# A change to a kernel

A Trainium2 kernel in raw Bass. Each change is traced through the code before it is run; then its result is given, and at the end why.

## The inputs

From the reference program:

~~~python
D_MODEL = 2048
BATCH = 1
SEQ = 256
DEPTH = 2
CTX_LEN = 256
GRID_W = 64
D_MIX = D_MODEL
ATT_WIDTH = D_MIX // 2
POOL_WIDTH = D_MIX // 4
CONV_WIDTH = D_MIX - ATT_WIDTH - POOL_WIDTH
ATT_HEADS = 8
ATT_HD = ATT_WIDTH // (2 * ATT_HEADS)
ATT_VD = 2 * ATT_HD
POOL_WINDOWS = (2, 4, 8, 16)
POOL_GROUPS = len(POOL_WINDOWS)
POOL_GD = POOL_WIDTH // POOL_GROUPS
CONV_K = 31
Q_BLOCK = 128
ROPE_BASE = 10000.0
EPS = 1e-6
SPLITS = (ATT_WIDTH, 2 * ATT_WIDTH, 3 * ATT_WIDTH, 4 * ATT_WIDTH,
          4 * ATT_WIDTH + POOL_WIDTH, 4 * ATT_WIDTH + 2 * POOL_WIDTH,
          4 * ATT_WIDTH + 2 * POOL_WIDTH + CONV_WIDTH,
          4 * ATT_WIDTH + 2 * POOL_WIDTH + 2 * CONV_WIDTH)
N_IN = 4 * ATT_WIDTH + 2 * POOL_WIDTH + 3 * CONV_WIDTH
DEPTH_2 = 1
HEAD_DIM = 128
N_ATTN_HEADS = 8
ATTN_WIDTH = N_ATTN_HEADS * HEAD_DIM
MOBA_BLOCK = 256
MOBA_TOPK = 3
Q_CHUNK = 32
ROPE_THETA = 10000.0
SSM_WIDTH = D_MODEL // 2
SSM_GROUP = 16
SSM_GROUPS = SSM_WIDTH // SSM_GROUP
def setup_inputs(seed=0):
    out = dict(first_inputs(seed))
    for name, value in second_inputs(seed + 1).items():
        if name != "x":
            out[name + "_2"] = value
    return out
def setup_inputs(seed=0):
    import zlib
    import numpy as np
    out = dict(_drawn_inputs(seed))
    spreads = {}
    factors = {'b_mod': 2.831,
     'norm_g': 3.64,
     'lambda_q1': 8.0,
     'lambda_k1': 8.0,
     'lambda_q2': 8.0,
     'lambda_k2': 8.0,
     'subln_g': 8.0,
     'pool_scale': 8.0,
     'b_dw': 8.0,
     'conv_ln_g': 8.0,
     'conv_ln_b': 8.0,
     'b_mod_2': 6.239,
     'norm1_g_2': 8.0,
     'q_norm_g_2': 8.0,
     'k_norm_g_2': 8.0,
     'ssm_lambda_re_2': 64.0,
     'ssm_lambda_im_2': 64.0,
     'ssm_log_dt_2': 64.0,
     'ssm_b_re_2': 64.0,
     'ssm_b_im_2': 64.0,
     'ssm_c_re_2': 64.0,
     'ssm_c_im_2': 64.0,
     'b_glu_2': 64.0,
     'norm2_g_2': 8.0,
     'conv_b_2': 33.16}
    for name, (base, spread) in spreads.items():
        noise = np.random.default_rng([zlib.crc32(name.encode()), seed]).standard_normal(out[name].shape)
        drawn = base * np.exp(spread * noise) if base else spread * noise
        out[name] = jnp.asarray(drawn.astype(out[name].dtype))
    for name, factor in factors.items():
        out[name] = (out[name] * factor).astype(out[name].dtype)
    return out
~~~

## The kernel

This version passes the check below. Parts that the changes do not touch are left out, as marked.

~~~python
import math
from contextlib import ExitStack
import numpy as np
import concourse.bass as bass
from concourse import mybir
P = 128
D = 2048
KT = D // P
T = 256
# ... lines 10 to 15 stand in the diff
SPECIAL = 2
FFN = 44
# ... lines 18 to 24 stand in the diff
    ("eps", 1), ("half_pi", 1),
]:
    VEC[_name] = (_at, _cols)
    _at += _cols
NVEC = _at
def feature_columns(v):
    return v.reshape(-1, P).T
def tiles_of(w):
    kt, nt = w.shape[0] // P, w.shape[1] // P
    return w.reshape(kt, P, nt, P).transpose(2, 1, 0, 3).reshape(nt, P, kt * P)
# ... lines 35 to 37 left out
def lay_out(a):
# ... lines 39 to 45 left out
    for l in range(2):
        out[f"w_in{l}"] = tiles_of(a["w_in"][l])[order]
        out[f"w_out{l}"] = tiles_of(a["w_out"][l])
        small = np.zeros((SPECIAL, P, UNIT), f)
# ... lines 50 to 56 stand in the diff
    out["w_abr"] = pairs_of(a["w_attn_br_2"][0])
    out["w_sbr"] = pairs_of(a["w_ssm_br_2"][0])
    out["w_out2"] = tiles_of(a["w_out_2"][0])
    up = tiles_of(a["w_up_2"][0])
    out["w_up"] = np.stack([up[:FFN], up[FFN:]], 1).reshape(2 * FFN, P, UNIT)
    down = a["w_down_2"][0].reshape(FFN, P, KT, P).transpose(2, 1, 0, 3)
    down = np.concatenate([down, np.zeros((KT, P, 48 - FFN, P), f)], 2)
    out["w_down"] = down.reshape(KT, P, 3, UNIT).transpose(0, 2, 1, 3).reshape(3 * KT, P, UNIT)
    vec = np.zeros((P, NVEC), f)
# ... lines 66 to 72 stand in the diff
                      ("q_g", "q_norm_g_2"), ("k_g", "k_norm_g_2"), ("b_glu", "b_glu_2"), ("norm2_g", "norm2_g_2"),
                      ("d_skip", "ssm_d_2")]:
        put(name, feature_columns(a[key]))
    put("w_dw", a["w_dw"].reshape(2, 31, 4, P).transpose(3, 0, 2, 1).reshape(P, -1))
# ... lines 77 to 84 left out
    half = np.arange(64, dtype=f)
# ... lines 86 to 119 left out
    pos = np.where(((m % 64) < 32)[:, None], (t // 64)[None, :], (t % 64)[None, :]).astype(f)
    ang = (pos * freq[m % 16][:, None]).astype(f)
    out["const"] = np.concatenate([eye, np.ones((P, P), f), rot1, rot2, mask, np.cos(ang), np.sin(ang)], 1).astype(f)
    cnt = np.stack([np.minimum(t + h, T) - np.maximum(t - h, 0) for h in (1, 2, 4, 8)])
# ... lines 124 to 130 stand in the diff
class Steps:
    def __init__(self, eng, sem):
        self.eng, self.sem, self.at, self.turn = eng, sem, 0, 0
    def mark(self, ins):
        ins.then_inc(self.sem, 1)
        self.at += 1
    def wait(self, back=0):
        self.eng.wait_ge(self.sem, self.at - back + self.turn)
    def loop(self, i, per_turn, start=0):
        self.turn, self.first, self.per_turn = (i - start) * per_turn, self.at, per_turn
    def end(self, turns):
        assert self.at - self.first == self.per_turn, (self.at - self.first, self.per_turn)
        self.at, self.turn = self.first + turns * self.per_turn, 0
def build(nc, dram, out):
# ... lines 145 to 148 left out
    ds = bass.ds
    def at(kib, name, shape, dt=f32):
        if kib:
            with nc.sbuf_tensor(f"skip_{name}", [P, int(kib * KB)], f32):
                with nc.sbuf_tensor(name, shape, dt) as t:
                    return t
# ... lines 155 to 160 stand in the diff
    H2H = at(0, "h2_high", [P, KT, T], f32r)
    H2L = at(16, "h2_low", [P, KT, T], f32r)
# ... lines 163 to 169 left out
    FH = at(32, "ffn_high", [P, FFN, T], f32r)
    FL = at(76, "ffn_low", [P, FFN, T], f32r)
    FT = at(120, "ffn_space", [P, 8, T])
    R2 = at(64, "region2", [P, 12288])
    GSH = at(72, "gelu_high", [P, 8, T], f32r)
    GSL = at(80, "gelu_low", [P, 8, T], f32r)
    R3 = at(112, "region3", [P, 8192])
    RAW = [at(144 + 8 * s, f"raw{s}", [P, UNIT]) for s in range(2)]
    WH = [at(160 + 8 * s, f"w_high{s}", [P, UNIT], f32r) for s in range(2)]
    WL = [at(176 + 8 * s, f"w_low{s}", [P, UNIT], f32r) for s in range(2)]
# ... lines 180 to 185 left out
    VE, CO, MODF, RCNT, GAIN, LAM = (small[n] for n in ("vec", "const", "mod", "rcount", "gain", "lam"))
    MX, NB, SM, RC, SS, RR, SG = (small[n] for n in ("mx", "nb", "sums", "rc", "ss", "rr", "sg"))
    MOD = MODF[:].rearrange("p (n c) -> p n c", c=3)
    IDENT, ONES, ROT1, ROT2, MASK = (CO[:, P * i:P * (i + 1)] for i in range(5))
# ... lines 190 to 195 stand in the diff
        return VE[:, VEC[name][0] + n:VEC[name][0] + n + cols]
    def vec_at(name, n):
        return VE[:, ds(VEC[name][0] + n, 1)]
    def tile(view, n):
        return view[:, ds(n, 1), :].rearrange("p a t -> p (a t)")
    BANK = [ctx.enter_context(nc.psum_tensor(f"bank{i}", [P, T2], f32)) for i in range(8)]
    L, AUX = BANK[:4], BANK[4:]
# ... lines 203 to 211 left out
    GATE_A = R2[:, 8192:12288].rearrange("p (n t) -> p n t", t=T)
    GATE_S = R3[:, 0:4096].rearrange("p (n t) -> p n t", t=T)
    U2, Q2, K2, V2 = (R2[:, 2048 * i:2048 * (i + 1)].rearrange("p (n t) -> p n t", t=T) for i in range(4))
# ... lines 215 to 241 left out
    def sem(name):
        if name not in sems:
            sems[name] = ctx.enter_context(nc.semaphore(name))
        return sems[name]
# ... lines 246 to 252 stand in the diff
              ("w_in2", 0, 64), ("w_glu", 0, 4), ("w_abr", 0, 8), ("w_sbr", 0, 8), ("w_out2", 0, 16),
              ("w_up", 0, 88), ("w_down", 0, 48)]
    UNITS = sum(n for _, _, n in STREAM)
    U_IN, U_SMALL, U_INB, U_OUT = [0, 70], [36, 106], [38, 108], [54, 124]
    U_IN2, U_GLU, U_ABR, U_SBR, U_OUT2, U_UP, U_DOWN = 140, 204, 208, 216, 224, 240, 328
# ... lines 258 to 260 left out
    def evacuated(eng, tiles):
        for b in range(4):
            eng.wait_ge(bank_free[b], 1 + tiles // 4)
# ... lines 264 to 278 left out
    def _(sp):
        sp.dma_start(VE[:], dram["vec"]).then_inc(sem("vec_in"), 16)
# ... lines 281 to 294 stand in the diff
            if u0 == 0:
                for s in range(2):
                    sp.dma_start(RAW[s][:], w[0, s]).then_inc(raw_in[s], 16)
# ... lines 298 to 304 stand in the diff
                two(i)
        u = 0
        for name, first, n in STREAM:
            if name == "w_in2":
                stream(name, 0, 8, u)
                w = dram["w_in2"].rearrange("(i s) p n -> i s p n", s=2)
# ... lines 311 to 317 stand in the diff
                    sp.dma_start(BST, dram["ssm_b"][ds(j + 1, 1)].rearrange("a p n -> (a p) n")).then_inc(sem("b_in"), 16)
                    sp.wait_ge(sem("ssm_w"), j + 1)
                    sp.dma_start(CST, dram["ssm_c"][ds(j + 1, 1)].rearrange("a p n -> (a p) n")).then_inc(sem("c_in"), 16)
# ... lines 321 to 323 left out
        for c in range(4):
            for s in range(2):
                sp.wait_ge(bank_free[s], 1 + T_DOWN // 4 + 2 * (c + 1))
            sp.dma_start(out[:, 4 * c:4 * c + 4, :], RES[:, 4 * c:4 * c + 4, :]).then_inc(sem("stored"), 16)
# ... lines 328 to 355 stand in the diff
                    .then_inc(sem("n_squsd"), 1)
        def product(bank, slot, blocks, k0, hi, lo, t0, n, first, last):
            for j, b in enumerate(blocks):
                h, l = (r[:, k0 + j, t0:t0 + n] for r in (hi, lo))
                w = slice(P * b, P * (b + 1))
                nc.tensor.matmul(bank[:, 0:n], WH[slot][:, w], h, start=first and j == 0, stop=False)
# ... lines 362 to 374 stand in the diff
            pe.wait_ge(sem("cv_conv"), l + 1)
            for c in range(4):
# ... lines 377 to 383 stand in the diff
                    pe.wait_ge(sem("cv_pooled"), 4 * l + g - 1)
# ... lines 385 to 396 stand in the diff
                    pe.wait_ge(sem("cv_pw"), 4 * l + n - 1)
                for c in range(4):
                    for half, wt in enumerate((WH[1], WL[1])):
# ... lines 400 to 406 stand in the diff
            jobs = JOBS[l]
# ... lines 408 to 475 left out
        for l in range(2):
            w = T2 if l == 0 else T
            t0 = T2 - w
# ... lines 479 to 507 left out
            last.then_inc(sem("ssm_b"), 1)
        def outputs(j, a):
# ... lines 510 to 516 left out
            last.then_inc(sem("ssm_c"), 1)
# ... lines 518 to 522 left out
        with pe.Fori(0, 7) as j:
            step_start(j)
            for a in range(4):
# ... lines 526 to 534 stand in the diff
            inputs(7, a)
# ... lines 536 to 539 left out
        with pe.Fori(0, 4) as i:
            for e in range(2):
# ... lines 542 to 544 left out
                nc.tensor.matmul(BANK[5][:, 0:T2], ONES, v["SQ"], start=True, stop=True).then_inc(sem("a2_ssum"), 1)
# ... lines 546 to 562 left out
            for g in range(4):
# ... lines 564 to 573 left out
                for c in range(nk // P):
                    last = nc.tensor.matmul(BANK[3][:, P * qt:P * (qt + 1)], v["VT"][e][:, P * c:P * (c + 1)],
                                            v["AT"][g % 2][:, P * c:P * (c + 1)], start=c == 0, stop=c == nk // P - 1)
                last.then_inc(sem("a2_pv"), 1)
# ... lines 578 to 589 stand in the diff
        pair_tiles(U_ABR, T_ABR, 8, YAH, YAL)
        pe.wait_ge(sem("ys_lo"), 4)
        pair_tiles(U_SBR, T_SBR, 8, YSH, YSL)
# ... lines 593 to 595 left out
        pe.wait_ge(sem("n_hl"), 16 * S_AT["b2"] + 2 + KT)
        tiles(U_UP, T_UP, 2 * FFN, H2H, H2L, 0, T)
        pe.wait_ge(sem("ffn_lo"), FFN)
# ... lines 599 to 609 stand in the diff
        def run(out, in_, func, bias=None, scale=None, accum=None):
            kw = {}
            if bias is not None:
                kw["bias"] = bias
            if scale is not None:
                kw["scale"] = scale
# ... lines 616 to 626 stand in the diff
                    act.wait_ge(sem("n_squsd"), 16 * N_AT[name] + 2 * i + s + 1)
                    run(as_src(NT_[:, s, 0:n], src), src(2 * i + s), ACT.Square).then_inc(sem("n_sq"), 1)
            act.wait_ge(sem("n_squsd"), 16 * N_AT[name] + 2 + KT)
            run(NT_[:, 6, 0:n], AUX[0][:, 0:n], ACT.Sqrt, bias=vec("eps"), scale=1.0 / D).then_inc(sem("n_std"), 1)
            act.wait_ge(sem("n_gain"), N_AT[name] + 1)
            with act.Fori(0, KT // 2) as i:
                for s in range(2):
# ... lines 634 to 640 left out
                    for j, (t0, shift, col) in enumerate(halves):
                        last = run(NT_[:, 4 + s, t0:t0 + T], NT_[:, 2 + s, t0:t0 + T], ACT.Identity,
                                   bias=MODF[:, ds(3 * k + 3 * shift + col, 1)], scale=GAIN[:, ds(2 * k + j, 1)])
                    last.then_inc(sem("n_hf"), 1)
                    act.wait_ge(sem("n_hf"), 16 * N_AT[name] + k + 3)
                    hi = HH if n == T2 else H2H
                    run(tile(hi, k), NT_[:, 4 + s, 0:n], ACT.Copy).then_inc(sem("n_hh"), 1)
# ... lines 648 to 661 stand in the diff
            J = len(jobs)
            QS, KS, VS, VT, PP, AA, AT, OC, TR, SD = att_views(l)
            with act.Fori(0, 4) as i:
                for e in range(2):
# ... lines 666 to 670 left out
                    run(VS[e], tile(v, h), ACT.Copy).then_inc(sem(nm + "_vs"), 1)
                for e in range(2):
                    act.wait_ge(sem(nm + "_vtr"), 2 * i + e + 1)
                    run(VT[e], BANK[5][:, 0:T2], ACT.Copy).then_inc(sem(nm + "_vt"), 1)
                def exps(g):
# ... lines 676 to 678 left out
                    for c in range(2):
                        last = run(PP[b][c][:, 0:nk], BANK[2 * b + c][:, 0:nk], ACT.Exp, bias=NB[:, 2 * b + c:2 * b + c + 1],
                                   scale=0.125, accum=SM[:, 2 * b + c:2 * b + c + 1])
# ... lines 682 to 708 left out
        def small(l):
# ... lines 710 to 714 left out
            run(up[:, 0, :], AUX[1][:, 0:w], ACT.Sqrt, bias=vec("eps"), scale=1.0 / 512).then_inc(sem("cv_std"), 1)
            act.wait_ge(sem("cv_nrm"), l + 1)
            for c in range(4):
# ... lines 718 to 739 stand in the diff
            else:
# ... lines 741 to 757 left out
                act.dma_start(R2[:, 0:8192], dram["xin"]).then_inc(sem("x_in"), 16)
# ... lines 759 to 766 left out
        act.dma_start(POSI, dram["positions"].broadcast_to([P, T])).then_inc(sem("pos_in"), 16)
        act.dma_start(STEPS, dram["steps"].broadcast_to([P, T])).then_inc(sem("steps_in"), 16)
        act.dma_start(BST, dram["ssm_b"][0]).then_inc(sem("b_in"), 16)
        act.dma_start(CST, dram["ssm_c"][0]).then_inc(sem("c_in"), 16)
# ... lines 771 to 783 left out
        def tables(q, slot, i=None):
# ... lines 785 to 788 left out
            own.wait()
            run(CTAB[:, sl], RN, ACT.Sin, bias=vec("half_pi"), scale=-2 * math.pi).then_inc(sem("tables"), 1)
        def stage_u(j):
            act.wait_ge(sem("ssm_b"), 1 + 4 * j)
            run(US, tile(U2, j), ACT.Copy).then_inc(sem("us_ready"), 1)
        evacuated(act, T_IN2 + 8)
        for j0, j1, func, dst in ((0, 3, ACT.Copy, QKV2), (3, 5, ACT.Sigmoid, GATE_A), (5, 7, ACT.Sigmoid, GATE_S)):
            with act.Fori(j0, j1) as j:
                own.loop(j, 4, j0)
                stage_u(j)
                for a in range(4):
# ... lines 800 to 808 stand in the diff
            tables(28 + a, a % 2)
        act.wait_ge(sem("gelu_in"), 1)
        run(US8, US8, ACT.Sigmoid, scale=2 * math.sqrt(2 / math.pi)).then_inc(sem("gelu_sig"), 1)
        v = att2_views()
        act.wait_ge(sem("gelu_g"), 1)
        with act.Fori(0, 4) as i:
# ... lines 815 to 828 left out
            def exps2(g):
                nk = JOBS2[g % 2][1]
                act.wait_ge(sem("a2_nb"), 4 * i + g + 1)
                run(v["PP"][g % 2][:, 0:nk], v["SS_"][g % 2][:, 0:nk], ACT.Exp, bias=NB[:, g % 2:g % 2 + 1],
                    accum=SM[:, g % 2:g % 2 + 1]).then_inc(sem("a2_exp"), 1)
            exps2(0)
            exps2(1)
            for g in range(4):
                nk = JOBS2[g % 2][1]
                act.wait_ge(sem("a2_tr"), 4 * i + g + 1)
                run(v["AT"][g % 2][:, 0:nk], BANK[2][:, 0:nk], ACT.Copy).then_inc(sem("a2_at"), 1)
                if g + 2 < 4:
                    exps2(g + 2)
                if g % 2 == 1:
                    act.wait_ge(sem("a2_pv"), 1 + 4 * i + g + 1)
                    run(tile(YAH, 2 * i + g // 2), BANK[3][:, 0:T], ACT.Copy).then_inc(sem("a2_yh"), 1)
        own.end(4)
# ... lines 846 to 857 stand in the diff
        highs(U_ABR, 16)
        with act.Fori(0, KT) as k:
            act.wait_ge(sem("m_sum"), k + 1)
            run(tile(MH, k), tile(GATE_A, k), ACT.Copy).then_inc(sem("m_hi"), 1)
        highs(U_OUT2, 16)
        act.wait_ge(sem("res3"), 16)
        norm("b2", src_res, T, [(0, 144, 2)])
# ... lines 865 to 875 stand in the diff
                    act.wait_ge(sem("ffn_prod"), 2 * i + m + 1)
# ... lines 877 to 887 stand in the diff
        own = Steps(dve, sem("dve_own"))
        def mul(o_, a, b):
            return V.tensor_tensor(o_, a, b, ALU.mult)
# ... lines 891 to 894 left out
        def seq(ins):
            own.mark(ins)
            own.wait()
        def norm(name, src, n, halves=(), gname=None, g0=0, final=False):
            hi, lo = (HH, HL) if n == T2 else (H2H, H2L)
            for j, (scale, col) in enumerate(halves):
                gain = GAIN[:].rearrange("p (k j) -> p k j", j=2)[:, :, j]
                last = V.scalar_tensor_tensor(gain, MOD[:, scale:scale + KT, col], 1.0, vec(gname, g0, KT), ALU.add, ALU.mult)
# ... lines 903 to 918 left out
        def small(l):
# ... lines 920 to 944 left out
            for off in [o_ for h in range(8) for o_ in (-1 - h, h + 1)][:15]:
                groups = [g for g in range(4) if -(1 << g) <= off < (1 << g)]
                for g in groups:
                    a, b = max(0, -off), min(T, T - off)
                    acc = st(y[:, g, :])[:, :, a:b]
                    own.wait(len(groups) - 1)
                    own.mark(add(acc, acc, st(up[:, g, :])[:, :, a + off:b + off]))
            own.wait()
# ... lines 953 to 956 left out
            own.wait()
            sub(y[:, 0:4, :], y[:, 0:4, :], up).then_inc(sem("cv_pool"), 1)
            dve.wait_ge(sem("cv_sum"), l + 1)
            for c in range(4):
                last = V.scalar_tensor_tensor(y[:, 4 + c, :], AUX[0][:, 0:w], -1.0 / 512, y[:, 4 + c, :], ALU.mult, ALU.add)
# ... lines 962 to 968 stand in the diff
            seq(V.reciprocal(up[:, 1, :], up[:, 0, :]))
            for c in range(4):
# ... lines 971 to 977 stand in the diff
            nm, jobs = f"at{l}", JOBS[l]
# ... lines 979 to 1040 left out
                gated(1)
            own.end(4)
# ... lines 1043 to 1062 stand in the diff
        for l in range(2):
            own.mark(V.scalar_tensor_tensor(LAM[:, l:l + 1], LAM[:, 5 + 2 * l:6 + 2 * l], -LAM_INIT[l],
                                            LAM[:, 4 + 2 * l:5 + 2 * l], ALU.add, ALU.subtract))
        dve.wait_ge(sem("const_in"), 16)
        for l in range(2):
# ... lines 1068 to 1076 left out
            if l == 0:
                dve.wait_ge(sem("x_in"), 32)
# ... lines 1079 to 1085 stand in the diff
                        V.scalar_tensor_tensor(tile(RES, n), L[s][:, T:T2], MODF[:, ds(3 * n + 3 * 32, 1)],
                                               tile(XIN, n)[:, T:T2], ALU.mult, ALU.add).then_inc(bank_free[s], 1)
                    else:
                        V.scalar_tensor_tensor(tile(RES, n), L[s][:, 0:T], MODF[:, ds(3 * n + 3 * 80, 1)],
                                               tile(RES, n), ALU.mult, ALU.add).then_inc(bank_free[s], 1)
            evacuated(dve, T_OUT[l] + 16)
            dve.sem_inc(sem(f"res{l + 1}"), 16)
        norm("fin", src_res, T, final=True)
        dve.wait_ge(sem("n_hf"), 16 * N_AT["fin"] + 2 + KT)
# ... lines 1095 to 1177 left out
            dve.wait_ge(sem("ssm_c"), 1 + 4 * j)
# ... lines 1179 to 1194 left out
        def scan(j, a):
            q = 4 * j + a
            sl = slice(512 * (a % 2), 512 * (a % 2) + 512)
            dve.wait_ge(sem("ssm_b"), 1 + q + 1)
            dve.wait_ge(sem("tables"), 1 + q + 1)
            dve.wait_ge(sem("ssm_c"), 1 + q)
# ... lines 1201 to 1205 left out
            for r in range(2):
                part = SW[:, T * r:T * (r + 1)]
# ... lines 1208 to 1213 left out
            dve.wait_ge(sem("ssm_c"), 1 + 4 * j + 4)
# ... lines 1215 to 1243 left out
        with dve.Fori(0, 4) as i:
# ... lines 1245 to 1283 left out
            for g in range(4):
# ... lines 1285 to 1292 left out
                if g % 2 == 1:
                    n = 2 * i + g // 2
                    dve.wait_ge(sem("a2_yh"), n + 1)
                    sub(tile(YAL, n), BANK[3][:, 0:T], tile(YAH, n)).then_inc(sem("a2_yl"), 1)
# ... lines 1297 to 1300 left out
        for c in range(4):
            r = (slice(None), slice(2 * c, 2 * c + 2), slice(None))
            mul(V2[r], V2[r], U2[r]).then_inc(sem("ys_mul"), 1)
        for c in range(4):
            r = (slice(None), slice(2 * c, 2 * c + 2), slice(None))
            dve.wait_ge(sem("ys_hi"), c + 1)
# ... lines 1307 to 1319 stand in the diff
        with dve.Fori(0, KT) as k:
            dve.wait_ge(sem("m_hi"), k + 1)
            sub(tile(ML, k), tile(GATE_A, k), tile(MH, k)).then_inc(sem("m_lo"), 1)
# ... lines 1323 to 1329 stand in the diff
        dve.sem_inc(sem("res3"), 16)
        norm("b2", src_res, T, [(160, 2)], "norm2_g", 0)
        with dve.Fori(0, FFN // 2) as i:
            own.loop(i, 4)
            for r in range(4):
                m, half = r // 2, r % 2
                n = 4 * i + r
                acc = FT[:, 2 * m + half, :]
                dve.wait_ge(sem("ffn_mid"), n + 1)
                seq(V.scalar_tensor_tensor(acc[:, 1:T], L[r][:, 0:T - 1], vec_at("conv_w", 3 * n + 1), acc[:, 1:T],
                                           ALU.mult, ALU.add))
                V.scalar_tensor_tensor(acc[:, 2:T], L[r][:, 0:T - 2], vec_at("conv_w", 3 * n), acc[:, 2:T],
                                       ALU.mult, ALU.add).then_inc(bank_free[r], 1)
                if half == 1:
                    for b in (r - 1, r):
                        dve.wait_ge(bank_free[b], 1 + T_UP // 4 + i + 1)
                    dve.sem_inc(sem("ffn_conv"), 2)
                    dve.wait_ge(sem("ffn_silu"), 2 * i + m + 1)
                    mul(FT[:, 4 + m, :], FT[:, 2 * m, :], FT[:, 2 * m + 1, :]).then_inc(sem("ffn_prod"), 1)
                    dve.wait_ge(sem("ffn_hi"), 2 * i + m + 1)
                    sub(tile(FL, 2 * i + m), FT[:, 4 + m, :], tile(FH, 2 * i + m)).then_inc(sem("ffn_lo"), 1)
        own.end(FFN // 2)
# ... lines 1352 to 1358 stand in the diff
def kernel(**inputs):
# ... lines 1360 to 1364 left out
    arrays, dram = {}, {}
    for name in ARRAYS:
        v = np.ascontiguousarray(laid[name])
        arrays[f"in_{name}"] = v
        dram[name] = nc.dram_tensor(f"in_{name}", v.shape, mybir.dt.from_np(v.dtype), kind="ExternalInput").ap()
# ... lines 1370 to 1374 left out
~~~

## The check

Each version is built for the chip and then run in the instruction-level simulator with its race detector on. The run must end, and the outputs must be finite and agree with the reference within bounds. A version can fail by a data race, a semaphore race, a deadlock, NaN or inf, wrong values, a read of memory that it has not written, or a refusal by the build. The simulator fills memory that was never written with NaN and refuses most reads of bytes that still belong to an earlier tile.

## Change 1, to the kernel above

~~~diff
--- before.py
+++ after.py
@@ -10,6 +10,7 @@
 T2 = 2 * T
 EPS = 1e-6
 KB = 256
+HALF = 8 * P
 UNIT = 16 * P
 A0_, B0_, UP_, GP_, GC_, Q_, K_, V_, GA_ = 0, 4, 8, 12, 16, 20, 28, 36, 44
 IN_TILES = 52
@@ -18,7 +19,7 @@
 VEC = {}
 _at = 0
 for _name, _cols in [
-    ("cvec", 48), ("b_mod", 192), ("norm_g", 32), ("subln_g", 2), ("pool_scale", 8), ("b_dw", 8), ("ln_g", 8),
+    ("b_mod", 192), ("norm_g", 32), ("subln_g", 2), ("pool_scale", 8), ("b_dw", 8), ("ln_g", 8),
     ("ln_b", 8), ("w_dw", 2 * 4 * 31), ("lam", 8), ("final_g", 16), ("norm1_g", 16), ("q_g", 1), ("k_g", 1),
     ("b_glu", 8), ("norm2_g", 16), ("d_skip", 8), ("conv_b", 88), ("conv_w", 88 * 3),
     ("lam_re", 64), ("lam_im", 64), ("log_dt", 64), ("inv_freq", 1), ("half0", 1), ("half1", 1), ("sign2pi", 1),
@@ -50,7 +51,8 @@
         small[0, :, :4 * P] = a["w_pool"][l].transpose(1, 0, 2).reshape(P, 4 * P)
         small[1] = a["w_pw2"][l].reshape(4, P, 4, P).transpose(1, 2, 0, 3).reshape(P, UNIT)
         out[f"w_small{l}"] = small
-    out["w_mods"] = np.concatenate([tiles_of(a["w_mod"][0]), tiles_of(a["w_mod"][1]), tiles_of(a["w_mod_2"][0])])
+    out["w_mods"] = np.concatenate([w.T.reshape(-1, P, D) for w in (a["w_mod"][0], a["w_mod"][1], a["w_mod_2"][0])])
+    out["cond"] = np.concatenate([a["c"][0], a["c_ctx"], a["c_2"][0]])[None]
     order2 = list(range(24, 32)) + list(range(24)) + list(range(32, 64))
     out["w_in2"] = tiles_of(a["w_in_2"][0])[order2]
     out["w_glu"] = pairs_of(a["w_glu_2"][0])
@@ -66,7 +68,6 @@
     def put(name, v):
         at, n = VEC[name]
         vec[:v.shape[0], at:at + n] = v
-    put("cvec", np.stack([feature_columns(v) for v in (a["c"][0], a["c_ctx"], a["c_2"][0])], 2).reshape(P, 48))
     put("b_mod", np.concatenate([feature_columns(v) for v in (a["b_mod"][0], a["b_mod"][1], a["b_mod_2"][0])], 1))
     for name, key in [("norm_g", "norm_g"), ("subln_g", "subln_g"), ("pool_scale", "pool_scale"), ("b_dw", "b_dw"),
                       ("ln_g", "conv_ln_g"), ("ln_b", "conv_ln_b"), ("final_g", "final_g"), ("norm1_g", "norm1_g_2"),
@@ -124,7 +125,7 @@
     out["rcount"] = (f(1) / cnt.astype(f)).reshape(1, 4 * T)
     out["steps"] = t.astype(f).reshape(1, T)
     return out
-ARRAYS = ["xin", "w_mods", "vec", "const", "rcount", "steps", "positions", "ssm_b", "ssm_c",
+ARRAYS = ["xin", "cond", "w_mods", "vec", "const", "rcount", "steps", "positions", "ssm_b", "ssm_c",
           "w_in0", "w_small0", "w_out0", "w_in1", "w_small1", "w_out1", "w_in2", "w_glu", "w_abr", "w_sbr",
           "w_out2", "w_up", "w_down"]
 LAM_INIT = [0.8 - 0.6 * math.exp(-0.3 * l) for l in range(2)]
@@ -155,6 +156,7 @@
         with nc.sbuf_tensor(name, shape, dt) as t:
             return t
     MODW = at(0, "mod_weights", [P, 8, UNIT])
+    MOD_POOL = [1, 2, 4, 5, 7]
     HH = at(0, "h_high", [P, KT, T2], f32r)
     HL = at(32, "h_low", [P, KT, T2], f32r)
     WS = at(0, "attention_space", [P, 16384])
@@ -190,6 +192,8 @@
     COS, SIN = CO[:, 5 * P:7 * P], CO[:, 7 * P:9 * P]
     XIN = R2[:, 0:8192].rearrange("p (k t) -> p k t", t=T2)
     NT_ = R2[:, 8192:12288].rearrange("p (n t) -> p n t", t=T2)
+    COND, JUNK = R3[:, 0:3 * D], R3[:, 3 * D:4 * D]
+    PROD = [R2[:, 8192 + UNIT * q:8192 + UNIT * (q + 1)] for q in range(2)]
     CT0 = R3[:, 0:4096].rearrange("p (k t) -> p k t", t=T)
     RES = R3[:, 4096:8192].rearrange("p (k t) -> p k t", t=T)
     def vec(name, n=0, cols=1):
@@ -246,7 +250,7 @@
     raw_in = [sem("raw_in0"), sem("raw_in1")]
     high_ready = sem("high_ready")
     split_ready = sem("split_ready")
-    units_done = sem("units_done")
+    halves_done = sem("halves_done")
     bank_free = [sem(f"bank_free{b}") for b in range(4)]
     STREAM = [("w_in0", 0, 36), ("w_small0", 0, 2), ("w_in0", 36, 16), ("w_out0", 0, 16),
               ("w_in1", 0, 36), ("w_small1", 0, 2), ("w_in1", 36, 16), ("w_out1", 0, 16),
@@ -281,14 +285,19 @@
         sp.dma_start(CO[:], dram["const"]).then_inc(sem("const_in"), 16)
         sp.dma_start(R2[:, 0:8192], dram["xin"]).then_inc(sem("x_in"), 16)
         sp.dma_start(RCNT[:], dram["rcount"].broadcast_to([P, 4 * T])).then_inc(sem("rcount_in"), 16)
+        sp.dma_start(COND, dram["cond"].broadcast_to([P, 3 * D])).then_inc(sem("cond_in"), 16)
         mods = dram["w_mods"].rearrange("(i s) p n -> i s p n", s=8)
         for s in range(8):
             sp.dma_start(MODW[:, s, :], mods[0, s]).then_inc(sem(f"mod_in{s}"), 16)
-        with sp.Fori(1, 24) as i:
-            for s in range(8):
-                sp.wait_ge(sem("mod_used"), 8 * i + s - 7)
-                sp.dma_start(MODW[:, s, :], mods[ds(i, 1), s].rearrange("a p n -> (a p) n")) \
-                    .then_inc(sem(f"mod_in{s}"), 16)
+        for first, end in ((1, 13), (13, 24)):
+            with sp.Fori(first, end) as i:
+                for s in range(8):
+                    if first == 1 and s in MOD_POOL:
+                        sp.wait_ge(sem("mod_sum"), 2 + 5 * i - 4 + MOD_POOL.index(s))
+                    else:
+                        sp.wait_ge(sem("mod_used"), 1 + 8 * i + s - 7)
+                    sp.dma_start(MODW[:, s, :], mods[ds(i, 1), s].rearrange("a p n -> (a p) n")) \
+                        .then_inc(sem(f"mod_in{s}"), 16)
         def stream(name, first, n, u0):
             w = dram[name].rearrange("(i s) p n -> i s p n", s=2)
             start = 0
@@ -298,7 +307,7 @@
                 start = 1
             def two(i):
                 for s in range(2):
-                    sp.wait_ge(split_ready, u0 - 1 + 2 * i + s)
+                    sp.wait_ge(split_ready, 2 * (u0 - 1) + 4 * i + 2 * s)
                     sp.dma_start(RAW[s][:], w[ds(first // 2 + i, 1), s].rearrange("a p n -> (a p) n")) \
                         .then_inc(raw_in[s], 16)
             with sp.Fori(start, n // 2) as i:
@@ -311,7 +320,7 @@
                 with sp.Fori(0, 7) as j:
                     for k in range(8):
                         s = k % 2
-                        sp.wait_ge(split_ready, u + 7 + 8 * j + k)
+                        sp.wait_ge(split_ready, 2 * (u + 7 + k) + 16 * j)
                         sp.dma_start(RAW[s][:], w[ds(4 * j + 4 + k // 2, 1), s].rearrange("a p n -> (a p) n")) \
                             .then_inc(raw_in[s], 16)
                     sp.wait_ge(sem("ssm_b"), 1 + 4 * j + 4)
@@ -328,28 +337,26 @@
         sp.wait_ge(sem("stored"), 64)
     @block.gpsimd
     def _(pool):
+        pool.wait_ge(sem("s_ready"), 1)
+        with pool.Fori(0, 12) as i:
+            for q, s in enumerate(MOD_POOL):
+                pool.wait_ge(sem(f"mod_in{s}"), 16 * i + 16)
+                pool.wait_ge(sem("mod_sum"), 5 * i + (q + 1 if q else 2))
+                nc.gpsimd.tensor_tensor(PROD[q % 2], MODW[:, s, :], COND[:, D:2 * D], ALU.mult) \
+                    .then_inc(sem("mod_prod"), 1)
         with pool.Fori(0, UNITS // 2) as i:
             for s in range(2):
-                pool.wait_ge(high_ready, 2 * i + s + 1)
-                nc.gpsimd.tensor_tensor(WL[s][:], RAW[s][:], WH[s][:], ALU.subtract).then_inc(split_ready, 1)
+                for half in range(2):
+                    part = slice(HALF * half, HALF * (half + 1))
+                    pool.wait_ge(high_ready, 4 * i + 2 * s + half + 1)
+                    nc.gpsimd.tensor_tensor(WL[s][:, part], RAW[s][:, part], WH[s][:, part], ALU.subtract) \
+                        .then_inc(split_ready, 1)
     @block.tensor
     def _(pe):
         for n in [f"at{l}_{m}" for l in range(2) for m in ("pv", "ot")] + ["ssm_b", "ssm_c", "a2_ssum", "a2_pv"]:
             pe.sem_inc(sem(n), 1)
         pe.sem_inc(sem("n_squsd"), 2)
-        pe.wait_ge(sem("s_ready"), 1)
-        scol = vec("cvec", 0, 48)
-        with pe.Fori(0, 24) as i:
-            for s in range(8):
-                pe.wait_ge(sem(f"mod_in{s}"), 16 * i + 16)
-                pe.wait_ge(sem("mod_out"), 8 * i + s + 1)
-                for k in range(KT):
-                    last = nc.tensor.matmul(BANK[s][:, 0:3], MODW[:, s, P * k:P * (k + 1)],
-                                            scol[:, 3 * k:3 * k + 3], start=k == 0, stop=k == KT - 1)
-                last.then_inc(sem("mod_used"), 1)
         def norm(name, n):
-            if name == "in0":
-                pe.wait_ge(sem("mod_out"), 8 + 192)
             for k in range(KT):
                 pe.wait_ge(sem("n_sq"), 16 * N_AT[name] + k + 1)
                 nc.tensor.matmul(AUX[0][:, 0:n], ONES, NT_[:, k % 2, 0:n], start=k == 0, stop=k == KT - 1) \
@@ -362,13 +369,16 @@
                 nc.tensor.matmul(bank[:, 0:n], WH[slot][:, w], l, start=False, stop=False)
                 end = nc.tensor.matmul(bank[:, 0:n], WL[slot][:, w], h, start=False,
                                        stop=last and j == len(blocks) - 1)
-            return end
+            end.then_inc(halves_done, 1)
+        def whole(u, i, per, bank, slot, hi, lo, t0, n):
+            for half in range(2):
+                pe.wait_ge(split_ready, 2 * u + half + 1 + 2 * per * i)
+                product(bank, slot, range(8 * half, 8 * half + 8), 8 * half, hi, lo, t0, n, half == 0, half == 1)
         def tiles(u0, t0_, n_tiles, hi, lo, t0, n):
             with pe.Fori(0, n_tiles // 4) as i:
                 for s in range(4):
-                    pe.wait_ge(split_ready, u0 + 4 * i + s + 1)
                     pe.wait_ge(bank_free[s], 1 + t0_ // 4 + i)
-                    product(L[s], s % 2, range(16), 0, hi, lo, t0, n, True, True).then_inc(units_done, 1)
+                    whole(u0 + s, i, 4, L[s], s % 2, hi, lo, t0, n)
         def small(l):
             w, q, k, v, up, uc, y = views(l)
             name = f"cv{l}"
@@ -377,7 +387,7 @@
                 last = nc.tensor.matmul(AUX[0][:, 0:w], ONES, y[:, 4 + c, :], start=c == 0, stop=c == 3)
             last.then_inc(sem("cv_sum"), 1)
             u = U_SMALL[l]
-            pe.wait_ge(split_ready, u + 1)
+            pe.wait_ge(split_ready, 2 * u + 2)
             pe.wait_ge(sem("cv_pool"), l + 1)
             for g in range(4):
                 if g >= 2:
@@ -385,12 +395,12 @@
                 for half, wt in enumerate((WH[0], WL[0])):
                     last = nc.tensor.matmul(AUX[2 + g % 2][:, 0:w], wt[:, P * g:P * (g + 1)].bitcast(f32),
                                             y[:, g, :], start=half == 0, stop=half == 1)
-                last.then_inc(sem("cv_poolmm") if g < 3 else units_done, 1)
+                last.then_inc(*((sem("cv_poolmm"), 1) if g < 3 else (halves_done, 2)))
             pe.wait_ge(sem("cv_sq"), l + 1)
             for c in range(4):
                 last = nc.tensor.matmul(AUX[1][:, 0:w], ONES, uc[:, c, :], start=c == 0, stop=c == 3)
             last.then_inc(sem("cv_var"), 1)
-            pe.wait_ge(split_ready, u + 2)
+            pe.wait_ge(split_ready, 2 * u + 4)
             pe.wait_ge(sem("cv_z"), l + 1)
             for n in range(4):
                 if n >= 2:
@@ -400,7 +410,7 @@
                         b = 4 * n + c
                         last = nc.tensor.matmul(AUX[n % 2][:, 0:w], wt[:, P * b:P * (b + 1)].bitcast(f32),
                                                 uc[:, c, :], start=c == 0 and half == 0, stop=c == 3 and half == 1)
-                last.then_inc(sem("cv_pwmm") if n < 3 else units_done, 1)
+                last.then_inc(*((sem("cv_pwmm"), 1) if n < 3 else (halves_done, 2)))
         def attention(l):
             w, q, k, v, up, uc, y = views(l)
             nm = f"at{l}"
@@ -526,9 +536,8 @@
                 inputs(j, a)
                 for r in range(2):
                     s = (2 * a + r) % 4
-                    pe.wait_ge(split_ready, U_IN2 + 9 + 8 * j + 2 * a + r)
                     pe.wait_ge(bank_free[s], 1 + (T_IN2 + 8) // 4 + 2 * j + a // 2)
-                    product(L[s], r, range(16), 0, H2H, H2L, 0, T, True, True).then_inc(units_done, 1)
+                    whole(U_IN2 + 8 + 2 * a + r, j, 8, L[s], r, H2H, H2L, 0, T)
                 outputs(j, a)
         step_start(7)
         for a in range(4):
@@ -578,12 +587,11 @@
         def pair_tiles(u0, t0_, units, hi, lo):
             with pe.Fori(0, units // 2) as i:
                 for r in range(2):
-                    pe.wait_ge(split_ready, u0 + 2 * i + r + 1)
                     for b in range(2):
                         s = 2 * r + b
                         pe.wait_ge(bank_free[s], 1 + t0_ // 4 + i)
-                        last = product(L[s], r, range(8 * b, 8 * b + 8), 0, hi, lo, 0, T, True, True)
-                    last.then_inc(units_done, 1)
+                        pe.wait_ge(split_ready, 2 * (u0 + r) + b + 1 + 4 * i)
+                        product(L[s], r, range(8 * b, 8 * b + 8), 0, hi, lo, 0, T, True, True)
         pe.wait_ge(sem("gelu_lo"), 1)
         pe.wait_ge(sem("a2_yl"), 1 + 8)
         pair_tiles(U_GLU, T_GLU, 4, GSH, GSL)
@@ -599,11 +607,13 @@
         with pe.Fori(0, 8) as i:
             for r in range(6):
                 s, third = r // 3, r % 3
-                pe.wait_ge(split_ready, U_DOWN + 6 * i + r + 1)
                 if third == 0:
                     pe.wait_ge(bank_free[s], 1 + T_DOWN // 4 + i)
-                product(L[s], r % 2, range(16 if third < 2 else FFN - 32), 16 * third, FH, FL, 0, T,
-                        third == 0, third == 2).then_inc(units_done, 1)
+                for half in range(2):
+                    pe.wait_ge(split_ready, 2 * (U_DOWN + r) + half + 1 + 12 * i)
+                    k0 = 16 * third + 8 * half
+                    product(L[s], r % 2, range(8 * half, 8 * half + min(8, FFN - k0)), k0, FH, FL, 0, T,
+                            k0 == 0, k0 + 8 >= FFN)
     @block.scalar
     def _(act):
         own = Steps(act, sem("act_own"))
@@ -616,11 +626,17 @@
             if accum is not None:
                 kw["accum_out"] = accum
             return nc.scalar.activation(out, in_, func, **kw)
-        def high(u, slot, i=0, per=0):
+        def high(u, slot, half, i=0, per=0):
+            part = slice(HALF * half, HALF * (half + 1))
             act.wait_ge(raw_in[slot], 16 * (u // 2 + 1) + 8 * per * i)
-            run(WH[slot][:], RAW[slot][:], ACT.Copy).then_inc(high_ready, 1)
-        def done(u, i=0, per=0):
-            act.wait_ge(units_done, u + 1 + per * i)
+            run(WH[slot][:, part], RAW[slot][:, part], ACT.Copy).then_inc(high_ready, 1)
+        def ahead(u, slot, i=0, per=0, between=None):
+            act.wait_ge(halves_done, 2 * u + 1 + 2 * per * i)
+            high(u + 2, slot, 0, i, per)
+            act.wait_ge(halves_done, 2 * u + 2 + 2 * per * i)
+            if between:
+                between()
+            high(u + 2, slot, 1, i, per)
         def norm(name, src, n, halves, final=None):
             with act.Fori(0, KT // 2) as i:
                 for s in range(2):
@@ -648,14 +664,12 @@
         def evac(u0, tiles_, w, func, dst, d0, lead=2):
             with act.Fori(0, tiles_ // 4) as i:
                 for s in range(4):
-                    done(u0 + s, i, 4)
-                    run(tile(dst, 4 * i + s + d0)[:, 0:w], L[s][:, 0:w], func).then_inc(bank_free[s], 1)
-                    high(u0 + s + 2, s % 2, i, 4)
+                    ahead(u0 + s, s % 2, i, 4, lambda: run(tile(dst, 4 * i + s + d0)[:, 0:w], L[s][:, 0:w], func)
+                          .then_inc(bank_free[s], 1))
         def highs(u0, n):
             with act.Fori(0, n // 2) as i:
                 for s in range(2):
-                    done(u0 + s, i, 2)
-                    high(u0 + s + 2, s, i, 2)
+                    ahead(u0 + s, s, i, 2)
         def attention(l):
             w, q, k, v, up, uc, y = views(l)
             nm, jobs = f"at{l}", JOBS[l]
@@ -718,22 +732,30 @@
                 last = run(uc[:, c, :], y[:, 4 + c, :], ACT.Silu, bias=vec("ln_b", 4 * l + c), scale=vec("ln_g", 4 * l + c))
             last.then_inc(sem("cv_z"), 1)
             for r in range(2):
-                done(U_SMALL[l] + r)
-                high(U_SMALL[l] + r + 2, r)
+                ahead(U_SMALL[l] + r, r)
         for b in range(4):
             act.sem_inc(bank_free[b], 1)
         for n in [f"at{l}_{m}" for l in range(2) for m in ("oc", "at")] + ["tables"]:
             act.sem_inc(sem(n), 1)
         act.sem_inc(sem("n_hf"), 2)
         act.wait_ge(sem("vec_in"), 16)
-        run(vec("cvec", 0, 48), vec("cvec", 0, 48), ACT.Silu).then_inc(sem("s_ready"), 1)
-        high(0, 0)
-        high(1, 1)
+        act.wait_ge(sem("cond_in"), 16)
+        run(COND, COND, ACT.Silu).then_inc(sem("s_ready"), 1)
+        act.sem_inc(sem("mod_sum"), 2)
+        act.wait_ge(sem("mod_zero"), 1)
+        with act.Fori(0, 12) as i:
+            for q, s in enumerate(MOD_POOL):
+                act.wait_ge(sem("mod_used"), 1 + 8 * i + s + 1)
+                act.wait_ge(sem("mod_prod"), 5 * i + q + 1)
+                run(PROD[q % 2], PROD[q % 2], ACT.Copy, accum=MODF[:, ds(24 * i + 3 * s + 1, 1)]).then_inc(sem("mod_sum"), 1)
+        for u in range(2):
+            for half in range(2):
+                high(u, u, half)
         act.wait_ge(sem("x_in"), 16)
         for l in range(2):
             w, q, k, v, up, uc, y = views(l)
             if l == 0:
-                act.wait_ge(sem("mod_out"), 8 + 192)
+                act.wait_ge(sem("mod_out"), 1)
                 norm("in0", src_in0, T2, [(0, 0, 1), (T, 0, 0)])
                 act.wait_ge(sem("lam_sum"), 1)
                 run(LAM[:, 4:8], AUX[1][:, 0:4], ACT.Exp).then_inc(sem("lam_exp"), 1)
@@ -800,9 +822,8 @@
                     tables(4 * j + a, a % 2)
                     for r in range(2):
                         t = 2 * a + r
-                        done(U_IN2 + 8 + t, j, 8)
-                        run(tile(dst, 8 * (j - j0) + t), L[t % 4][:, 0:T], func).then_inc(bank_free[t % 4], 1)
-                        high(U_IN2 + 10 + t, r, j, 8)
+                        ahead(U_IN2 + 8 + t, r, j, 8, lambda: run(tile(dst, 8 * (j - j0) + t), L[t % 4][:, 0:T], func)
+                              .then_inc(bank_free[t % 4], 1))
             own.end(j1 - j0)
         stage_u(7)
         for a in range(4):
@@ -846,12 +867,12 @@
         run(GSH[:], U2, ACT.Copy).then_inc(sem("gelu_hi"), 1)
         with act.Fori(0, 2) as i:
             for r in range(2):
-                done(U_GLU + r, i, 2)
-                for b in range(2):
-                    n = 4 * i + 2 * r + b
-                    run(tile(V2, n), L[2 * r + b][:, 0:T], ACT.Sigmoid, bias=vec_at("b_glu", n)) \
-                        .then_inc(bank_free[2 * r + b], 1)
-                high(U_GLU + r + 2, r, i, 2)
+                def gates():
+                    for b in range(2):
+                        n = 4 * i + 2 * r + b
+                        run(tile(V2, n), L[2 * r + b][:, 0:T], ACT.Sigmoid, bias=vec_at("b_glu", n)) \
+                            .then_inc(bank_free[2 * r + b], 1)
+                ahead(U_GLU + r, r, i, 2, gates)
         for c in range(4):
             act.wait_ge(sem("ys_mul"), c + 1)
             run(YSH[:, 2 * c:2 * c + 2, :], V2[:, 2 * c:2 * c + 2, :], ACT.Copy).then_inc(sem("ys_hi"), 1)
@@ -865,11 +886,10 @@
         with act.Fori(0, FFN // 2) as i:
             for r in range(4):
                 m, half = r // 2, r % 2
-                done(U_UP + r, i, 4)
                 n = 4 * i + r
-                run(FT[:, 2 * m + half, :], L[r][:, 0:T], ACT.Identity, bias=vec_at("conv_b", n),
-                    scale=vec_at("conv_w", 3 * n + 2)).then_inc(sem("ffn_mid"), 1)
-                high(U_UP + r + 2, r % 2, i, 4)
+                ahead(U_UP + r, r % 2, i, 4, lambda: run(
+                    FT[:, 2 * m + half, :], L[r][:, 0:T], ACT.Identity, bias=vec_at("conv_b", n),
+                    scale=vec_at("conv_w", 3 * n + 2)).then_inc(sem("ffn_mid"), 1))
                 if half == 1:
                     act.wait_ge(sem("ffn_conv"), 2 * (2 * i + m) + 2)
                     run(FT[:, 2 * m + 1, :], FT[:, 2 * m + 1, :], ACT.Silu).then_inc(sem("ffn_silu"), 1)
@@ -877,11 +897,9 @@
                     run(tile(FH, 2 * i + m), FT[:, 4 + m, :], ACT.Copy).then_inc(sem("ffn_hi"), 1)
         with act.Fori(0, 7) as i:
             for r in range(6):
-                done(U_DOWN + r, i, 6)
-                high(U_DOWN + r + 2, r % 2, i, 6)
+                ahead(U_DOWN + r, r % 2, i, 6)
         for r in range(4):
-            done(U_DOWN + 42 + r)
-            high(U_DOWN + 44 + r, r % 2)
+            ahead(U_DOWN + 42 + r, r % 2)
     @block.vector
     def _(dve):
         V = nc.vector
@@ -962,7 +980,7 @@
             last.then_inc(sem("cv_cen"), 1)
             evacuated(dve, tiles_ + 20)
             for g in range(4):
-                dve.wait_ge(sem("cv_poolmm") if g < 3 else units_done, 3 * l + g + 1 if g < 3 else U_SMALL[l] + 1)
+                dve.wait_ge(sem("cv_poolmm") if g < 3 else halves_done, 3 * l + g + 1 if g < 3 else 2 * U_SMALL[l] + 2)
                 V.scalar_tensor_tensor(y[:, 8 + g, :], AUX[2 + g % 2][:, 0:w], vec("pool_scale", 4 * l + g), y[:, 8 + g, :],
                                        ALU.mult, ALU.mult).then_inc(sem("cv_pooled"), 1)
             dve.wait_ge(sem("cv_std"), l + 1)
@@ -971,7 +989,7 @@
                 last = mul(y[:, 4 + c, :], y[:, 4 + c, :], up[:, 1, :])
             last.then_inc(sem("cv_nrm"), 1)
             for n in range(4):
-                dve.wait_ge(sem("cv_pwmm") if n < 3 else units_done, 3 * l + n + 1 if n < 3 else U_SMALL[l] + 2)
+                dve.wait_ge(sem("cv_pwmm") if n < 3 else halves_done, 3 * l + n + 1 if n < 3 else 2 * U_SMALL[l] + 4)
                 mul(y[:, 12 + n, :], AUX[n % 2][:, 0:w], y[:, 12 + n, :]).then_inc(sem("cv_pw"), 1)
         def attention(l):
             w, q, k, v, up, uc, y = views(l)
@@ -1043,20 +1061,37 @@
         dve.wait_ge(sem("vec_in"), 16)
         for n in [f"at{l}_{m}" for l in range(2) for m in ("y", "on")] + ["ssm_read", "ssm_y", "a2_vv", "a2_qk", "a2_yl"]:
             dve.sem_inc(sem(n), 1)
-        dve.sem_inc(sem("mod_out"), 8)
+        V.memset(MODF[:], 0.0).then_inc(sem("mod_zero"), 1)
         dve.sem_inc(sem("n_hl"), 2)
         lamv = vec("lam", 0, 8)[0:64, :].rearrange("p (n c) -> p n c", c=2)
         mul(LAM[0:64, 0:4], lamv[:, :, 0], lamv[:, :, 1]).then_inc(sem("lam_prod"), 1)
         for l in range(2):
             last = V.tensor_scalar(SG[:, l:l + 1], vec("subln_g", l), 1.0 - LAM_INIT[l], None, ALU.mult)
         own.mark(last)
-        with dve.Fori(0, 24) as i:
-            for s in range(8):
-                n = 8 * i + s
-                dve.wait_ge(sem("mod_used"), n + 1)
-                V.tensor_scalar(MODF[:, ds(24 * i + 3 * s, 3)], BANK[s][:, 0:3], vec_at("b_mod", n), None, ALU.add) \
-                    .then_inc(sem("mod_out"), 1)
-        dve.wait_ge(sem("mod_out"), 8 + 192)
+        own.wait()
+        dve.wait_ge(sem("mod_zero"), 1)
+        dve.wait_ge(sem("s_ready"), 1)
+        dve.sem_inc(sem("mod_used"), 1)
+        def modulate(first, end, cond):
+            with dve.Fori(first, end) as i:
+                for s in range(8):
+                    dve.wait_ge(sem(f"mod_in{s}"), 16 * i + 16)
+                    for n, c in enumerate(cond(s)):
+                        over = n == len(cond(s)) - 1 and not (first == 0 and s in MOD_POOL)
+                        if not over:
+                            dve.wait_ge(sem("mod_used"), 1 + 8 * i + s)
+                        last = V.scalar_tensor_tensor(MODW[:, s, :] if over else JUNK, MODW[:, s, :], 1.0,
+                                                      COND[:, D * c:D * (c + 1)], ALU.mult, ALU.mult,
+                                                      accum_out=MODF[:, ds(24 * i + 3 * s + c, 1)])
+                    last.then_inc(sem("mod_used"), 1)
+        modulate(0, 12, lambda s: (0,) if s in MOD_POOL else (0, 1))
+        modulate(12, 24, lambda s: (2,))
+        dve.wait_ge(sem("mod_used"), 1 + 192)
+        dve.wait_ge(sem("mod_sum"), 2 + 12 * 5)
+        own.wait()
+        V.tensor_tensor(MOD, MOD, vec("b_mod", 0, 192).unsqueeze(2).broadcast_to([P, 192, 3]), ALU.add) \
+            .then_inc(sem("mod_out"), 1)
+        dve.wait_ge(sem("mod_out"), 1)
         dve.wait_ge(sem("x_in"), 16)
         norm("in0", src_in0, T2, [(16, 1), (16, 0)], "norm_g", 0)
         dve.wait_ge(sem("lam_exp"), 1)
@@ -1079,7 +1114,7 @@
             with dve.Fori(0, 4) as i:
                 for s in range(4):
                     n = 4 * i + s
-                    dve.wait_ge(units_done, U_OUT[l] + n + 1)
+                    dve.wait_ge(halves_done, 2 * U_OUT[l] + 2 * n + 2)
                     if l == 0:
                         V.scalar_tensor_tensor(tile(CT0, n), L[s][:, 0:T], MODF[:, ds(3 * n + 3 * 32 + 1, 1)],
                                                tile(XIN, n)[:, 0:T], ALU.mult, ALU.add)
@@ -1307,13 +1342,14 @@
             sub(YSL[r], V2[r], YSH[r]).then_inc(sem("ys_lo"), 1)
         with dve.Fori(0, 4) as i:
             for s in range(4):
-                dve.wait_ge(units_done, U_ABR + 2 * i + s // 2 + 1)
-                mul(tile(GATE_A, 4 * i + s), L[s][:, 0:T], tile(GATE_A, 4 * i + s)).then_inc(bank_free[s], 1)
+                n = 4 * i + s
+                dve.wait_ge(halves_done, 2 * U_ABR + n + 1)
+                mul(tile(GATE_A, n), L[s][:, 0:T], tile(GATE_A, n)).then_inc(bank_free[s], 1)
         evacuated(dve, T_ABR + 16)
         with dve.Fori(0, 4) as i:
             for s in range(4):
                 n = 4 * i + s
-                dve.wait_ge(units_done, U_SBR + 2 * i + s // 2 + 1)
+                dve.wait_ge(halves_done, 2 * U_SBR + n + 1)
                 mul(tile(GATE_S, n), L[s][:, 0:T], tile(GATE_S, n)).then_inc(bank_free[s], 1)
                 dve.wait_ge(bank_free[s], 1 + T_SBR // 4 + i + 1)
                 add(tile(GATE_A, n), tile(GATE_A, n), tile(GATE_S, n)).then_inc(sem("m_sum"), 1)
@@ -1323,7 +1359,7 @@
         with dve.Fori(0, 4) as i:
             for s in range(4):
                 n = 4 * i + s
-                dve.wait_ge(units_done, U_OUT2 + n + 1)
+                dve.wait_ge(halves_done, 2 * U_OUT2 + 2 * n + 2)
                 V.scalar_tensor_tensor(tile(RES, n), L[s][:, 0:T], MODF[:, ds(3 * n + 3 * 128 + 2, 1)], tile(RES, n),
                                        ALU.mult, ALU.add).then_inc(bank_free[s], 1)
         evacuated(dve, T_OUT2 + 16)
@@ -1352,7 +1388,7 @@
         with dve.Fori(0, 8) as i:
             for s in range(2):
                 n = 2 * i + s
-                dve.wait_ge(units_done, U_DOWN + 3 * n + 3)
+                dve.wait_ge(halves_done, 2 * U_DOWN + 6 * n + 6)
                 V.scalar_tensor_tensor(tile(RES, n), L[s][:, 0:T], MODF[:, ds(3 * n + 3 * 176 + 2, 1)], tile(RES, n),
                                        ALU.mult, ALU.add).then_inc(bank_free[s], 1)
     ctx.close()
~~~

### Trace

1. The hunks, in order.
 - Constants: `HALF = 8 * P`; `cvec` leaves VEC; `w_mods` becomes transposed rows; new `cond` array.
 - Views: `MOD_POOL`, `COND`, `JUNK` (region3), `PROD` (region2). `units_done` becomes `halves_done`.
 - SP: `cond_in` load, two refill loops on `mod_sum`/`mod_used`, `split_ready` thresholds doubled.
 - Pool: product loop (`mod_prod`), then the split by halves.
 - PE: modulation matmuls removed; `product` increments `halves_done`; `whole`; `small`, `pair_tiles` and down by halves.
 - ACT: `high` by half, `ahead`, Silu over `COND`, row sums into `MODF`.
 - DVE: memset of `MODF`, `modulate`, one bias add, new `halves_done` thresholds.

2. Space. `COND` is R3 floats 0..6143 and `JUNK` 6144..8191, which exactly fills 8192. `PROD` is R2 8192..12287, the end of R2's 12288, while `x_in` fills only 0..8191. `MODW` is 8×2048×4 = 64 KiB at 0, ending where R2 starts. Nothing overlaps.

3. Is the arithmetic right? `w.T.reshape(-1, P, D)` gives row 128n+p of the transposed weight on partition p. The sum over D of row times silu(cond) is output feature 128n+p, column n, as `feature_columns` lays out `b_mod`. Tiles number 48+48+96 = 192 = 24×8. Trips 0..11 need conditions 0 and 1, trips 12..23 condition 2. DVE does c=0 for every s in trips 0..11 and c=1 for s in 0, 3, 6; Pool and ACT do c=1 for 1, 2, 4, 5, 7 into `24 * i + 3 * s + 1`. The index agrees. Unused columns are read by the final add, but the memset wrote them, and both `mod_zero` waits precede the sums. `cond` needs `c_ctx` one-dimensional; its draw is not printed.

4. Do the two PROD slots hold with five products a trip? Slot is q % 2, so q=4 and the next trip's q=0 both use slot 0. `mod_sum` starts at 2. For q=0 the wait is 5i+2, all 5i sums done, so q=4 of the last trip is consumed. For q=1 it is 5i+2, covering q=3 of the last trip. For q=2 it is 5i+3, sum 5i+1 done, that is q=0. For q=4 it is 5i+5, sum 5i+3 done, that is q=2. At i=0 the first two pass on ACT's `sem_inc` of 2. Every slot is released before its rewrite.

5. Is MODW reloaded too early? SP at i=1, s=1 waits `mod_sum` ≥ 2+5-4+0 = 3: the first sum done. ACT issued it after `mod_prod` ≥ 1 (Pool has read the slot) and `mod_used` ≥ 1+1+1 = 3 (DVE has finished s=0 and s=1). At i=12, s=7: 2+60-4+4 = 62 = 2+60, the last sum. Other slots wait 1+8i+s-7, which is 1 plus the completions through tile 8(i-1)+s. From i=13 Pool is out, and the same formula covers all eight.

6. DVE outputs. For s=0 the first instruction writes `JUNK`, the second writes `MODW[:, 0, :]` in place. The second reads and overwrites the same `MODW[:, 0, :]` that the first reads, with no wait between the two. `JUNK` rewrites wait `mod_used` ≥ 1+8i+s, so the tile before has completed. Pool never reads s=0, 3, 6, and for its own slots in trips 0..11 `over` is false, so DVE leaves the bytes alone. In trips 12..23 each slot is overwritten only after Pool's loop has released it.

7. Hand-over. DVE waits `mod_used` ≥ 193 and `mod_sum` ≥ 62 before adding `b_mod` and raising `mod_out`. ACT waits `mod_out` ≥ 1 before `norm("in0")` writes NT_ (over PROD) and later HH (over MODW). PE has lost its waits on `s_ready` and `mod_out`, but its first norm matmul waits `n_sq`, which ACT raises after `mod_out`; it reads no VE now, and the banks held no modulation results. PE has no wait on `const_in`; what orders its read of `ONES` after that DMA is not traced here.

8. Could startup deadlock? ACT runs the 12 trips before `high(0, ...)`; they need Pool, DVE and SP refills, none of which needs a `high`. SP then finishes its loop on DVE alone and loads RAW. No cycle.

9. Split by halves. `high_ready` waits are 4i+2s+half+1: unit 0 gives 1, 2; unit 1 gives 3, 4. Reload of unit u needs unit u-2 split, 2(u-1): `2 * (u0 - 1) + 4 * i + 2 * s` equals that. For w_in2, 2(u+7+k)+16j is twice the old count. Pool's split reads RAW after ACT's copy, so both readers are covered.

10. WH/WL reuse. `ahead(u)` copies half 0 of u+2 after `halves_done` ≥ 2u+1. Blocks 0..7 are the first product's, columns 0..1023, and the Trainium skill's TensorE page says matmuls complete in program order. Half 1 waits 2u+2. Pool's WL write follows `high_ready`, so it inherits this. In `small`, one increment of 2 replaces two; both waits are then met with the whole unit read. A matmul carrying an increment of 2 is new here: the skill overview gives compute increments as 1, which leaves some doubt about acceptance, though `then_inc` takes the count and DMAs pass 16.

11. Product indices. `whole` passes k0 = 8*half with j from 0: k = 0..7, 8..15; start only at half 0, stop only at half 1. Down, third=2: k0=32 with 8 blocks, k0=40 with min(8, 4)=4; `k0 + 8 >= FFN` is 40≥44 false, then 48≥44 true. `pair_tiles` keeps k0=0 with its own bank per half.

12. DVE thresholds. ABR n=4i+s: unit 2i+s//2, half s%2, so 2·U_ABR+n+1. Out: 2n+2. Down: last unit 3n+2, giving 6n+6. All match.

13. Does copying half 0 before the evacuation stall w_in2? At t=6 ACT waits for a RAW load behind SP's `ssm_b` ≥ 1+4j+4 and `ssm_w` ≥ j+1. PE's `inputs(j, 3)` precedes t=6, and t=7's weights were copied at t=5; t=7's bank was freed at t=3. PE therefore advances through `outputs(j, 3)` without this evacuation. The incrementer of `ssm_w` is not printed, but the old order also blocked on it right after t=6.

14. Operands: Pool's product touches SBUF only; DVE's two SBUF inputs both start at partition 0; sums are fp32. The lambdas are called within the same trip, so captured indices are current.

15. Forecast. The riskiest access is Pool's overwrite of PROD slot 0 across trips, closed by the wait 5i+2. Remaining doubt lies in builder acceptance of the increment of 2 and of register-indexed `accum_out`. Nothing traced leads to a failure, so a pass is expected.

Verdict before the run: it passes the check (chance of passing: 82 in 100).

### Result

The version passed the check.

## Why change 1 passed

A near version failed with a data race:

~~~text
RaceCondition: Single-core race (core 0)
WRITE(region3) without proper synchronization with prior op WRITE(region3) which is DVE instruction #5, but this WRITE is only synchronized with DVE instructions through #4.
Prior Instruction I-9069 : DVE TensorScalarPtr out=[dt.float32@region3_set+6144:[[8192, 128], [1, 2048]], dt.float32@mod_sb_set:R[DVE_tmp_9067][[576, 128], [1, 1]]] in=[dt.float32@mod_weights_set:[[16384, 128], [1, 2048]], 1, dt.float32@region3_set:[[8192, 128], [1, 2048]]] op0=AluOpType.mult reverse0=False op1=AluOpType.mult reverse1=False apply_transpose=False is_tensor_scalar_addr=False is_scalar_tensor_tensor=True is_tensor_tensor_scan=False negate_second_output=False 
[cut]
~~~

From that version to this one (the hunks that bear on the fault; 3 others are left out):

~~~diff
--- before.py
+++ after.py
@@ -1067,16 +1070,22 @@
         own.mark(last)
         own.wait()
+        dve.wait_ge(sem("mod_zero"), 1)
         dve.wait_ge(sem("s_ready"), 1)
+        dve.sem_inc(sem("mod_used"), 1)
         def modulate(first, end, cond):
             with dve.Fori(first, end) as i:
                 for s in range(8):
                     dve.wait_ge(sem(f"mod_in{s}"), 16 * i + 16)
-                    for c in cond(s):
-                        last = V.scalar_tensor_tensor(JUNK, MODW[:, s, :], 1.0, COND[:, D * c:D * (c + 1)], ALU.mult,
-                                                      ALU.mult, accum_out=MODF[:, ds(24 * i + 3 * s + c, 1)])
+                    for n, c in enumerate(cond(s)):
+                        over = n == len(cond(s)) - 1 and not (first == 0 and s in MOD_POOL)
+                        if not over:
+                            dve.wait_ge(sem("mod_used"), 1 + 8 * i + s)
+                        last = V.scalar_tensor_tensor(MODW[:, s, :] if over else JUNK, MODW[:, s, :], 1.0,
+                                                      COND[:, D * c:D * (c + 1)], ALU.mult, ALU.mult,
+                                                      accum_out=MODF[:, ds(24 * i + 3 * s + c, 1)])
                     last.then_inc(sem("mod_used"), 1)
         modulate(0, 12, lambda s: (0,) if s in MOD_POOL else (0, 1))
         modulate(12, 24, lambda s: (2,))
-        dve.wait_ge(sem("mod_used"), 192)
+        dve.wait_ge(sem("mod_used"), 1 + 192)
         dve.wait_ge(sem("mod_sum"), 2 + 12 * 5)
         own.wait()
~~~

It could most easily have broken at the discarded elementwise output of `modulate`. Every `scalar_tensor_tensor` there must write 2048 columns nobody reads, while only `accum_out` matters. The near version sent all of them to `JUNK`; its only wait inside the loop is on `mod_in`, and none is on the `JUNK` write before. Its message names `region3_set+6144`, which is `JUNK`, and a write synchronized with DVE instructions only through #4 while the prior write is #5. I-9069 reads `region3_set` at offset 0, so it is a `c = 0` product; the later write is cut off, likely the next `JUNK` product.

The rule comes from the message: two DVE writes to the same bytes need a wait or an explicit drain between them, and program order does not satisfy the race detector.

Here the last product of tiles that Pool does not share goes in place, `MODW[:, s, :] if over else JUNK`. Each remaining `JUNK` write first meets `dve.wait_ge(sem("mod_used"), 1 + 8 * i + s)`. With the seed of 1, tile s=0 of trip 0 waits for 1; its `c = 1` product goes to `MODW`. Tile s=1 waits for 2, so tile 0 is complete before `JUNK` is rewritten. From trip 12 on `over` is always true and `JUNK` is not written.

The trace in hindsight. The forecast was right. Step 6 decided it: it separates the `JUNK` write from the in-place write and finds the wait that orders `JUNK` rewrites, the very place where the near version failed. Step 15 puts the greatest risk in the `PROD` slots; the near run points to `JUNK`, which step 6 had closed.

The result settles the open doubts of steps 10 and 15, the increment of 2 on a matmul and the register-indexed `accum_out`, for build and simulator. It also settles step 3's shape of `c_ctx`. Steps 3 and 13 leaned on unprinted lines and said so: the `c_ctx` draw and the incrementer of `ssm_w`. No chip run is shown.

To carry over. When a reduction is kept only for its `accum_out`, check that consecutive instructions writing the same scratch output have a wait or an explicit drain between them, even on one engine, because the race detector counts the unread write too.
